# A change to a kernel

A Trainium2 kernel in raw Bass for eight cores. Each change is traced through the code before it is run; then its result is given, and at the end why.

## The reference

~~~python
import math
import jax, jax.numpy as jnp
from jax import lax
import numpy as np
D_MODEL = 1024
BATCH = 8
SEQ = 2048
DEPTH = 1
DEC_BATCH = 128
DEC_SEQ = 8
PAST_LEN = 16384
PAGE_SIZE = 128
D_MIX = D_MODEL
D_REC = D_MIX // 2
D_CONV = D_MIX - D_REC
H_REC = 4
DK = D_REC // H_REC
DV = D_REC // H_REC
CONV_W = 3
D_FF = 4 * D_MODEL
CHUNK = 64
N_MOD = 6
N_IN = 4 * D_REC + 3 * D_CONV
SPLITS = (D_REC, 2 * D_REC, 3 * D_REC, 4 * D_REC,
          4 * D_REC + D_CONV, 4 * D_REC + 2 * D_CONV)
EPS = 1e-6
kernel_name = "hymba_hgrn2_shortconv_adaln_step"
def rms_norm(x):
    xf = x.astype(jnp.float32)
    y = xf * lax.rsqrt(jnp.mean(xf * xf, axis=-1, keepdims=True) + EPS)
    return y.astype(x.dtype)
def hgrn2_chunked(q, k, logf, v, s0):
    b, l, h, dk = q.shape
    dv = v.shape[-1]
    c = math.gcd(l, CHUNK)
    n = l // c
    f32 = jnp.float32
    q = q.astype(f32).reshape(b, n, c, h, dk)
    k = k.astype(f32).reshape(b, n, c, h, dk)
    logf = logf.astype(f32).reshape(b, n, c, h, dk)
    v = v.astype(f32).reshape(b, n, c, h, dv)
    cum = jnp.cumsum(logf, axis=2)
    last = cum[:, :, -1:]
    q_dec = q * jnp.exp(cum)
    k_dec = k * jnp.exp(-cum)
    scores = jnp.einsum("bntHk,bnsHk->bnHts", q_dec, k_dec)
    causal = jnp.tril(jnp.ones((c, c), dtype=bool))
    scores = jnp.where(causal, scores, 0.0)
    o_intra = jnp.einsum("bnHts,bnsHv->bntHv", scores, v)
    k_end = k * jnp.exp(last - cum)
    upd = jnp.einsum("bnsHk,bnsHv->nbHkv", k_end, v)
    decay = jnp.exp(last[:, :, 0]).transpose(1, 0, 2, 3)
    def step(s, inp):
        d, u = inp
        return d[..., None] * s + u, s
    s_fin, s_prev = lax.scan(step, s0.astype(f32), (decay, upd))
    o_inter = jnp.einsum("bntHk,nbHkv->bntHv", q_dec, s_prev)
    o = (o_intra + o_inter).reshape(b, l, h, dv)
    return o, s_fin
def short_conv(u, buf, w):
    l = u.shape[1]
    full = jnp.concatenate([buf.astype(u.dtype), u], axis=1)
    y = w[0] * full[:, 0:l]
    for j in range(1, CONV_W):
        y = y + w[j] * full[:, j:j + l]
    return y, full[:, -(CONV_W - 1):]
def hybrid_layer(x, c, s_rec, s_conv, lb, w_ada, b_ada, w_in, w_conv, g_onorm,
                 w_out, w_up, w_down):
    bsz, l, _ = x.shape
    mod = jax.nn.silu(c) @ w_ada + b_ada
    sh1, sc1, g1, sh2, sc2, g2 = jnp.split(mod[:, None, :], N_MOD, axis=-1)
    h = rms_norm(x) * (1 + sc1) + sh1
    proj = h @ w_in
    q, fz, i, g, gb, gc, hv = jnp.split(proj, SPLITS, axis=-1)
    fz32 = fz.astype(jnp.float32).reshape(bsz, l, H_REC, DK)
    lb_h = lb.reshape(H_REC, DK)
    logf = jnp.log(lb_h + (1.0 - lb_h) * jax.nn.sigmoid(fz32))
    k = (1.0 - lb_h) * jax.nn.sigmoid(-fz32)
    o_rec, s_rec_new = hgrn2_chunked(q.reshape(bsz, l, H_REC, DK), k, logf,
                                     i.reshape(bsz, l, H_REC, DV), s_rec)
    o_rec = o_rec * lax.rsqrt(jnp.mean(o_rec * o_rec, axis=-1, keepdims=True) + EPS)
    o_rec = (o_rec.reshape(bsz, l, D_REC) * g_onorm).astype(x.dtype) * jax.nn.silu(g)
    y_conv, s_conv_new = short_conv(gc * hv, s_conv, w_conv)
    o_conv = gb * y_conv
    mix = jnp.concatenate([o_rec, o_conv], axis=-1) @ w_out
    x = x + g1 * mix
    h2 = rms_norm(x) * (1 + sc2) + sh2
    x = x + g2 * (jnp.square(jax.nn.relu(h2 @ w_up)) @ w_down)
    return x, s_rec_new.astype(s_rec.dtype), s_conv_new.astype(s_conv.dtype)
def setup_inputs(seed: int = 0) -> dict:
    key = jax.random.key(seed)
    ks = jax.random.split(key, 16)
    f32 = jnp.float32
    nrm = lambda k, shp, s: jax.random.normal(k, shp, f32) * s
    return {
        "x_prompt": nrm(ks[0], (BATCH, SEQ, D_MODEL), 1.0),
        "x_sample": nrm(ks[1], (DEC_BATCH, DEC_SEQ, D_MODEL), 1.0),
        "state_rec": nrm(ks[2], (DEPTH, DEC_BATCH, H_REC, DK, DV), 1.0),
        "state_conv": nrm(ks[3], (DEPTH, DEC_BATCH, CONV_W - 1, D_CONV), 1.0),
        "c_prompt": nrm(ks[4], (BATCH, D_MODEL), 1.0),
        "c_sample": nrm(ks[5], (DEC_BATCH, D_MODEL), 1.0),
        "lower_bounds": nrm(ks[6], (DEPTH + 1, D_REC), 0.1),
        "w_ada": nrm(ks[7], (DEPTH, D_MODEL, N_MOD * D_MODEL), 0.5 * D_MODEL ** -0.5),
        "b_ada": nrm(ks[8], (DEPTH, N_MOD * D_MODEL), 0.02),
        "w_in": nrm(ks[9], (DEPTH, D_MODEL, N_IN), D_MODEL ** -0.5),
        "w_conv": nrm(ks[10], (DEPTH, CONV_W, D_CONV), CONV_W ** -0.5),
        "g_onorm": 1.0 + nrm(ks[11], (DEPTH, D_REC), 0.02),
        "w_out": nrm(ks[12], (DEPTH, D_MIX, D_MODEL), D_MIX ** -0.5),
        "w_up": nrm(ks[13], (DEPTH, D_MODEL, D_FF), D_MODEL ** -0.5),
        "w_down": nrm(ks[14], (DEPTH, D_FF, D_MODEL), D_FF ** -0.5),
        "g_final": 1.0 + nrm(ks[15], (D_MODEL,), 0.02),
    }
def reference(x_prompt, x_sample, state_rec, state_conv, c_prompt, c_sample,
              lower_bounds, w_ada, b_ada, w_in, w_conv, g_onorm, w_out, w_up,
              w_down, g_final):
    lbs = jnp.cumsum(jax.nn.softmax(lower_bounds.astype(jnp.float32), axis=0), axis=0)
    xp, xs = x_prompt, x_sample
    rec_p, conv_p, rec_s, conv_s = [], [], [], []
    for layer in range(DEPTH):
        wl = (w_ada[layer], b_ada[layer], w_in[layer], w_conv[layer], g_onorm[layer],
              w_out[layer], w_up[layer], w_down[layer])
        s_rec0 = jnp.zeros((xp.shape[0], H_REC, DK, DV), state_rec.dtype)
        s_conv0 = jnp.zeros((xp.shape[0], CONV_W - 1, D_CONV), state_conv.dtype)
        xp, sr_p, sc_p = hybrid_layer(xp, c_prompt, s_rec0, s_conv0, lbs[layer], *wl)
        xs, sr_s, sc_s = hybrid_layer(xs, c_sample, state_rec[layer], state_conv[layer],
                                      lbs[layer], *wl)
        rec_p.append(sr_p)
        conv_p.append(sc_p)
        rec_s.append(sr_s)
        conv_s.append(sc_s)
    y_prompt = rms_norm(xp) * g_final
    y_sample = rms_norm(xs) * g_final
    new_rec_prompt = jnp.stack(rec_p)
    new_conv_prompt = jnp.stack(conv_p)
    new_rec_sample = jnp.stack(rec_s)
    new_conv_sample = jnp.stack(conv_s)
    return (y_prompt, y_sample, new_rec_prompt, new_conv_prompt, new_rec_sample, new_conv_sample)
~~~

## The kernel

This version passes the check below. Parts that the changes do not touch are left out, as marked.

~~~python
import heapq
import math
from contextlib import ExitStack
import numpy as np
import concourse.bass as bass
import concourse.mybir as mybir
from concourse.ap import AP
from concourse.bass_utils import run_bass_kernel_spmd
F32 = mybir.dt.float32
BF16 = mybir.dt.bfloat16
ALU = mybir.AluOpType
AF = mybir.ActivationFunctionType
EPS = 1e-6
NCORES = 8
CR8, CSL, NCF = 0, 16, 33
CI, CM64, CM8, NCD, CO, CS64, CS8, NCB_ = 0, 128, 256, 384, 384, 512, 1024, 1536
ENGS = ["pe", "act", "dve", "pool", "sp"]
class Buf:
    __slots__ = ("name", "w", "r", "rng", "group", "ov", "dram", "sub", "old")
    def __init__(self, name, rng=None, group=None):
        self.name = name
        self.w = None
        self.r = []
        self.rng = rng
        self.group = group
        self.ov = None
        self.sub = {}
        self.old = []
    def renew(self):
        self.r, self.sub, self.old = [], {}, [o for o in self.all() if o is not None]
    def all(self):
        return self.old + [self.w] + self.r + [o for w, r in self.sub.values() for o in [w] + r]
# ... lines 33 to 35 left out
class Prog:
    DMA_BW = 330.0
    HW_SHARE = 0.15
    SWDGE_DEPTH = 6
    LAT = {"pe": 200.0, "act": 180.0, "dve": 180.0, "pool": 200.0, "sp": 60.0}
    OWN = 190.0
    PE_SLACK = 300.0
    DMA_SLACK = 4000.0
    POOL_SLACK = 3000.0
    BANKS = ["B%d" % i for i in range(8)]
    CAPS = {"G": (2, 4), "M": (1, 2), "N": (0, 1), "U": (2, 3), "O": (1, 2), "D": (0, 1), "P": (0, 2), "X": (0, 8), "Y": (0, 1)}
    FIFO = "PXUN"
    def __init__(self, nc):
        self.nc = nc
        self.ops = []
        self.bufs = {}
        self.chans = {}
        self.base = 0
        self.swdge = []
        self.tenants = []
        self.vb_of = {}
    def bank(self, cls):
        k = len(self.tenants)
        name = "%s~%d" % (cls, k)
        self.bufs[name] = Buf(name)
        self.tenants.append((cls, name))
        self.vb_of[name] = k
        return k, name
    def buf(self, name, rng=None, group=None):
        assert name not in self.bufs, name
        x = self.bufs[name] = Buf(name, rng, group)
        return x
    def b(self, name):
        x = self.bufs.get(name)
        if x is None:
            x = self.bufs[name] = Buf(name)
        return x
    def overlaps(self, x):
        if x.ov is None:
            x.ov = []
            if x.rng is not None:
                for y in self.bufs.values():
                    if y is not x and y.rng is not None and y.rng[0] < x.rng[1] and x.rng[0] < y.rng[1]:
                        if x.group is None or x.group != y.group:
                            x.ov.append(y)
        return x.ov
    def op(self, eng, fn, r=(), w=(), cost=100.0, dma=None, prio=None):
        o = Op()
        o.eng, o.fn, o.cost, o.dma = eng, fn, cost, dma
        o.idx = len(self.ops)
        o.prio = self.base + o.idx if prio is None else prio
        o.signal = False
# ... lines 88 to 91 left out
        def add(d, raw):
            if d is None or d is o:
                return
            preds[d.idx] = preds.get(d.idx, False) or raw
        for x, s in reads:
            if s:
                add(x.sub[s][0] if s in x.sub and x.sub[s][0] is not None else x.w, True)
            else:
                add(x.w, True)
# ... lines 101 to 116 left out
        o.chan = None
        if dma is not None and eng == "pool":
            if len(self.swdge) >= self.SWDGE_DEPTH:
                o.preds.append((self.swdge[-self.SWDGE_DEPTH], True))
            self.swdge.append(o)
        if dma is not None:
            key = eng + ((":in:" + writes[0][0].name) if (writes and (writes[0][0].rng is not None or not reads)) else (":out:" + reads[0][0].name))
            o.chan = key
            self.chans.setdefault(key, 0)
# ... lines 126 to 132 left out
        for x, s in reads:
            if (x, s) not in writes and (x, "") not in writes:
                if s:
                    x.sub.setdefault(s, (None, []))[1].append(o)
# ... lines 137 to 140 left out
    def schedule(self):
        ops = self.ops
        succ = [[] for _ in ops]
        for o in ops:
            o.nleft = len(o.preds)
            o.est = 0.0
            for d, raw in o.preds:
# ... lines 148 to 153 left out
        ev = []
        left = [0] * len(self.tenants)
        members = [[] for _ in self.tenants]
        for o in ops:
            for v in o.vbs:
                left[v] += 1
                members[v].append(o)
        home = [None] * len(self.tenants)
        idle = list(self.BANKS)
        count = {c: 0 for c in self.CAPS}
        turn = {c: [v for v in reversed(range(len(self.tenants))) if self.tenants[v][0] == c] for c in self.CAPS}
        last_in = {}
        follow = []
        def room(o):
            for v in o.vbs:
                if home[v] is None:
                    c = self.tenants[v][0]
                    if c in self.FIFO and v != turn[c][len(turn[c]) - 1]:
                        return False
                    spare = len(idle) - sum(max(0, min(lo - count[k], len(turn[k]))) for k, (lo, hi) in self.CAPS.items() if k != c)
                    if count[c] >= self.CAPS[c][1] or (spare <= 0 if count[c] >= self.CAPS[c][0] else not idle):
                        return False
            return True
        def settle(o):
            for v in o.vbs:
                if home[v] is None:
                    home[v] = idle.pop(0)
                    turn[self.tenants[v][0]].remove(v)
                    count[self.tenants[v][0]] += 1
                    for d in members[last_in[home[v]]] if home[v] in last_in else ():
                        follow.append((o.idx, d.idx))
                    last_in[home[v]] = v
        S = {"seq": 0, "tq": 0.0, "win": 0, "wbusy": 0.0, "cold": True}
        def push(t, kind, o):
            S["seq"] += 1
            heapq.heappush(ev, (t, S["seq"], kind, o))
        def rates():
            hw = [k for k in ("sp", "act") if queue[k]]
            if queue["pool"]:
                r = {k: self.HW_SHARE / len(hw) for k in hw}
                r["pool"] = 1.0 - (self.HW_SHARE if hw else 0.0)
                return r
            return {k: 1.0 / len(hw) for k in hw}
        def next_fluid():
            r = rates()
            return S["tq"] + min(queue[k][0][1] / v for k, v in r.items()) if r else None
        def advance(to):
            while S["tq"] < to - 1e-9:
                r = rates()
                if not r:
                    S["tq"] = to
                    return
                step = min(min(queue[k][0][1] / v for k, v in r.items()), to - S["tq"])
                S["tq"] += step
                for k, v in r.items():
                    queue[k][0][1] -= v * step
                for k in r:
                    if queue[k][0][1] <= 1e-6:
# ... lines 212 to 214 left out
            def roll(to):
                while (S["win"] + 1) * 3413.0 <= to:
                    S["cold"] = S["wbusy"] < 0.5 * 3413.0
                    S["wbusy"] = 0.0
                    S["win"] += 1
# ... lines 220 to 229 left out
        def start(e, now):
            if busy[e]:
                return
            while late[e] and late[e][0][0] <= now + 1e-6:
                o = heapq.heappop(late[e])[2]
                heapq.heappush(ready[e], (o.prio, o.idx, o))
# ... lines 236 to 256 left out
        def finish(o, now):
# ... lines 258 to 261 left out
            for q in succ[o.idx]:
                if q.dma is not None and q.eng == "pool" and o.dma is None:
                    x = now + self.LAT[o.eng] + self.POOL_SLACK
                elif o.dma is not None:
# ... lines 266 to 281 left out
        while True:
            nf = next_fluid()
            if not ev and nf is None:
                break
            if not ev or (nf is not None and nf < ev[0][0]):
                advance(nf + 1e-9)
                continue
# ... lines 289 to 306 left out
            else:
                start(o.eng, t)
        stuck = {self.tenants[v][1]: left[v] for v in range(len(home)) if home[v] is not None and left[v] > 0}
        assert sum(len(v) for v in order.values()) == len(ops), ("banks held", stuck, len(idle))
        self.model_end = end
        return home, {e: [o.idx for o in order[e]] for e in ENGS}, follow
    def ordered(self, plan):
        for i, d in plan[2]:
            self.ops[i].preds.append((self.ops[d], False))
        return {e: [self.ops[i] for i in plan[1][e]] for e in ENGS}
    def emit(self, plan):
# ... lines 318 to 328 left out
        emitted = set()
        total = len(self.ops)
        while len(emitted) < total:
            moved = False
            for e in ENGS:
                while ptr[e] < len(order[e]):
                    o = order[e][ptr[e]]
                    if any(d.idx not in emitted for d, _ in o.preds):
# ... lines 337 to 339 left out
                    for d, raw in sorted(o.preds, key=lambda x: -pos[x[0].idx]):
                        if d.chan is not None:
                            key, val = d.chan, d.chn
                        else:
                            if d.eng == e and o.chan is None and e == "pe":
                                continue
                            key, val = d.eng, pos[d.idx] + 1
# ... lines 347 to 350 left out
                    for key in list(need):
                        val, d = need[key]
                        if any(k2 != key and d2.snap.get(key, 0) >= val for k2, (v2, d2) in need.items()):
                            del need[key]
                    for key, (val, d) in need.items():
# ... lines 356 to 372 left out
        with ExitStack() as es:
            esem = {e: es.enter_context(nc.semaphore("sem_" + e)) for e in ["pe", "act", "dve", "pool"]}
            csem = {}
            for i, c in enumerate(self.chans):
                csem[c] = es.enter_context(nc.semaphore("ch%d" % i))
# ... lines 378 to 400 left out
            def _(t):
                run("pe", t)
            @block.scalar
            def _(t):
                run("act", t)
            @block.vector
            def _(t):
                run("dve", t)
            @block.gpsimd
            def _(t):
                run("pool", t)
            @block.sync
            def _(t):
                run("sp", t)
def nfree(ap):
    n = 1
    for d in ap.shape[1:]:
        n *= d
    return n
def build_program():
    return assemble(assemble(None))
def assemble(plan):
    nc = bass.Bass("TRN2", target_bir_lowering=False)
    def din(name, shape):
        return nc.dram_tensor(name, shape, F32, kind="ExternalInput").ap()
    def dout(name, shape):
        return nc.dram_tensor(name, shape, F32, kind="ExternalOutput").ap()
# ... lines 428 to 435 left out
    x1_d = nc.dram_tensor("x1", [17, 128, 1024], F32, kind="Internal").ap()
    rows_d = nc.dram_tensor("rows", [2, 51, 1024], BF16, kind="Internal").ap()
    kv_d = nc.dram_tensor("kvs", [2, 128, 512], BF16, kind="Internal").ap()
    P = Prog(nc)
    es = ExitStack()
    es.enter_context(nc.allow_non_contiguous_dma(reason="small one-time strided vector loads / state rows"))
    def mm(specs, r, w, prio=None):
        specs = list(specs)
        def fn(e):
            ins = None
            for (o_, l_, r_, st, sp_) in specs:
                ins = e.matmul(o_, lhsT=l_, rhs=r_, start=st, stop=sp_, skip_group_check=True)
            return ins
        c = sum(max(nfree(s[2]) * 0.4167 + 2.5, 25.0) for s in specs)
        return P.op("pe", fn, r, w, c, prio=prio)
    def tr(specs, r, w, prio=None):
        specs = list(specs)
        def fn(e):
            ins = None
            for (o_, i_, id_) in specs:
                ins = e.transpose(out=o_, in_=i_, identity=id_)
            return ins
        return P.op("pe", fn, r, w, 56.0 * len(specs), prio=prio)
    def act(out, in_, func, r, w, scale=None, bias=None, accum=None, prio=None):
        kw = {}
# ... lines 461 to 471 left out
    def vec_cost(eng, ap, mode):
        n = nfree(ap)
        return (75.0 + n * 1.042 / mode) if eng == "dve" else (100.0 + n * 2.3)
    def tt(eng, out, in0, in1, op, r, w, prio=None, mode=1.0):
        return P.op(eng, lambda e: e.tensor_tensor(out=out, in0=in0, in1=in1, op=op), r, w, vec_cost(eng, out, mode), prio=prio)
    def ts(eng, out, in0, s1, s2, op0, op1, r, w, prio=None, mode=2.0):
        if op1 is None:
            f = lambda e: e.tensor_scalar(out=out, in0=in0, scalar1=s1, scalar2=None, op0=op0)
        else:
            f = lambda e: e.tensor_scalar(out=out, in0=in0, scalar1=s1, scalar2=s2, op0=op0, op1=op1)
        return P.op(eng, f, r, w, vec_cost(eng, out, mode), prio=prio)
    def stt(out, in0, scalar, in1, op0, op1, r, w, prio=None):
        return P.op("dve", lambda e: e.scalar_tensor_tensor(out=out, in0=in0, scalar=scalar, in1=in1, op0=op0, op1=op1),
                    r, w, vec_cost("dve", out, 1.0) + 45.0, prio=prio)
    def scan(out, d0, d1, r, w, prio=None):
        return P.op("dve", lambda e: e.tensor_tensor_scan(out=out, data0=d0, data1=d1, initial=0.0, op0=ALU.mult, op1=ALU.add),
                    r, w, vec_cost("dve", out, 0.5), prio=prio)
    def copy(eng, out, in_, r, w, prio=None):
        if eng == "act":
            return act(out, in_, AF.Copy, r, w, prio=prio)
        return P.op(eng, lambda e: e.tensor_copy(out=out, in_=in_), r, w, vec_cost(eng, out, 1.0), prio=prio)
    def memset(eng, ap, val, w):
        return P.op(eng, lambda e: e.memset(ap, val), [], w, 200.0)
    def dma(eng, out, in_, r, w, nbytes, prio=None, after=()):
        c = {"pool": 1000.0, "sp": 600.0, "act": 100.0}[eng]
        o = P.op(eng, lambda e: e.dma_start(out=out, in_=in_), r, w, c, dma=float(nbytes), prio=prio)
        o.preds += [(d, True) for d in after]
        return o
    at = {"p": 0}
    top = {"m": 0}
    def place(name, shape, dt=F32, offset=None):
        n = 1
        for d in shape[1:]:
            n *= d
        size = n * (4 if dt == F32 else 2)
        size = (size + 31) // 32 * 32
        if offset is None:
            offset = at["p"]
            at["p"] += size
        t = nc.alloc_sbuf_tensor_at(name, shape, dt, offset=SB0 + offset)
        return t, (offset, offset + size)
    def one(name, shape, dt=F32, offset=None):
        t, rg = place(name, shape, dt, offset)
        P.buf(name, rg)
        return t
    SB0 = (nc.sbuf_base + 63) // 64 * 64
    SBN = nc.sbuf_usable_end - SB0
    class Ring:
        def __init__(self, name, n, shape, dt=F32, offset=None):
            self.t, self.names, self.i = [], [], 0
            for k in range(n):
                t, rg = place("%s%d" % (name, k), shape, dt, offset)
                if offset is not None:
                    offset = rg[1]
                P.buf("%s%d" % (name, k), rg)
                self.t.append(t)
                self.names.append("%s%d" % (name, k))
            self.end = rg[1]
        def take(self):
            k = self.i % len(self.t)
            self.i += 1
            P.bufs[self.names[k]].renew()
            return self.t[k], self.names[k]
# ... lines 535 to 552 left out
    def mix_slot(i, offset=None):
        t, rg = place("mix%d" % i, [128, 8, 256], BF16, offset)
        for j in range(8):
            P.buf("mix%d_%d" % (i, j), (rg[0] + j * 512, rg[0] + (j + 1) * 512))
        mix.append(t)
# ... lines 558 to 580 left out
    WX = Ring("WX", 4, [128, 512], F32, offset=u0 + 16384)
# ... lines 582 to 598 left out
    WR = Ring("W", 9, [128, 512])
    class View(Ring):
        def __init__(self, items):
            self.t, self.names, self.i = [x[0] for x in items], [x[1] for x in items], 0
    wall = list(zip(WR.t, WR.names)) + list(zip(WX.t, WX.names))
    NBR = View(wall[0:2]); WT = View(wall[2:5]); WF = View(wall[5:9]); ER = View(wall[9:13])
# ... lines 605 to 607 left out
    xnR = Ring("xn", 2, [128, 1024])
    xrR = Ring("xr", 3, [128, 1024])
    xG = at["p"]
    Gp = one("Gp", [128, 1024]); Gs = one("Gs", [128, 1024])
    SR = Ring("S", 2, [128, 512], F32, offset=xG + 4096)
# ... lines 613 to 638 left out
    PSB = {n_: nc.alloc_psum_tensor(n_, [128, 512], F32) for n_ in Prog.BANKS}
    class Banks:
        def __init__(self, cls):
            self.cls = cls
        def take(self):
            k, n = P.bank(self.cls)
            return PSB[plan[0][k] if plan else "B0"], n
    GA, MR, NR, UR, OR, DR, PR, GB, YB = (Banks(c) for c in "GMNUODPXY")
# ... lines 647 to 649 left out
    def load_ada(j):
        t, n = (ada0R if j < 4 else adaR).take()
        ada_slot[j] = (t, n)
        dma("pool", flat(t), wada_d[j], [], [n], MB2)
    def load_in(j):
        dma("pool", flat(win[j]), win_d[j], [], [win_n[j]], MB2)
    def load_states():
        for q in range(2):
            dma("pool", flat(St[q]), srec_d[:, q * 4096:(q + 1) * 4096], [], [St_n[q]], MB2)
    def load_out(j):
        dma("pool", flat(wout[j]), wout_d[j], [], [wout_n[j]], MB2)
    def load_up(j):
        dma("pool", flat(wup[j]), wup_d[j], [], [wup_n[j]], MB2)
    def load_dn(j, after=()):
        dma("pool", flat(wdn[j]), wdn_d[j], [], [wdn_n[j]], MB2, after=after)
# ... lines 665 to 699 left out
    def gate_rows(bi, g, half, dst, dst_n):
# ... lines 701 to 718 left out
        dma("sp", rows_d[g][:, half * 512:(half + 1) * 512], dst, [dst_n], ["rows%d_%d" % (g, half)], 51 * 1024)
    def fetch_rows(g, buf):
        x, xn = buf
        v = x[:].bitcast(BF16)[0:51, 0:1024]
        dma("sp", v, rows_d[g], ["rows%d_0" % g, "rows%d_1" % g], [xn], 51 * 2048)
        return v, xn
    def spread(buf):
        x, xn = buf
        v = x[:].bitcast(BF16)[0:51, 0:128]
        copy("dve", v.rearrange("p (s t) -> p s t", t=8), selb[0:51, 1:17].unsqueeze(2).to_broadcast([51, 16, 8]), ["selb"], [xn])
        return v, xn
    def select(row, row_n, half, banks, sel=None):
        G, gn = (Gs, "Gs") if sel else (Gp, "Gp")
        bank, bn = banks.take()
        lhs, ln_ = sel if sel else (selb[0:51, 0:1].to_broadcast([51, 128]), "selb")
        mm([(bank[:, :], lhs, row, True, True)], [ln_, row_n], [bn])
        copy("act", G[:, half * 512:(half + 1) * 512], bank[:, :], [bn], ["%s#%d" % (gn, half)])
    def rstd(src, src_n, junk, junk_n):
        s_, sn = stR.take()
        act(junk, src, AF.Square, [src_n], [junk_n, sn], accum=s_[:])
        act(s_[:], s_[:], AF.Ln, [sn], [sn], scale=1.0 / 1024, bias=EPS)
        act(s_[:], s_[:], AF.Exp, [sn], [sn], scale=-0.5)
        return s_, sn
    def fetch(src_d, rdeps, ring=None, eng="act"):
        x, xn = (ring or xnR).take()
        dma(eng, x[:], src_d, rdeps, [xn], 128 * 4096)
        return x, xn
    def normed(src_d, rdeps, buf=None):
        x, xn = buf or fetch(src_d, rdeps)
        nb, nbn = NBR.take()
        nbv = nb[:].bitcast(BF16)
        s_, sn = rstd(x[:], xn, nbv, nbn)
        ts("dve", nbv, x[:], s_[:], None, ALU.mult, None, [xn, sn], [nbn])
        return nbv, nbn
# ... lines 753 to 788 left out
    def norm_first(ti):
        hi = (0, 2, 1)[ti]
        hcnt[0] += 1
        nbs = [normed(None, None, x) for x in xs_first[ti]]
        for jh in range(2):
            M, Mn = NR.take()
            Mb = M[:, :].bitcast(BF16)
            for b in range(2):
                tr([(Mb[:, j * 256 + b * 128:j * 256 + (b + 1) * 128], nbs[b][0][:, (jh * 4 + j) * 128:(jh * 4 + j + 1) * 128], ident)
                    for j in range(4)], [nbs[b][1], "cB"], [Mn])
            copy("act" if jh else "dve", nT[ti][:, jh * 4:(jh + 1) * 4, :], Mb[:, :].rearrange("p (j t) -> p j t", t=256), [Mn], ["nT%d#%d" % (ti, jh)])
        return hT[hi], "hT%d" % hi
    def load_first(ti):
        xs_first[ti] = [fetch(xp_d[(ti * 2 + b) * 128:(ti * 2 + b + 1) * 128, :], [], xeR if ti == 1 else None, "pool") for b in range(2)]
    def mod_first(ti, shift):
        h, hn = hs[ti]
        for jj in range(8):
            if shift:
                ts("dve", h[:, jj, :], nT[ti][:, jj, :], modT[:, 8 + jj, 0:1], modT[:, jj, 0:1], ALU.mult, ALU.add,
                   ["nT%d#%d" % (ti, jj // 4), "modT0#%d" % (jj // 4), "modT1#%d" % (jj // 4)], ["%s#%d" % (hn, jj)])
            else:
                ts("dve", h[:, jj, :], nT[ti][:, jj, :], modT[:, 8 + jj, 0:1], None, ALU.mult, None, ["nT%d#%d" % (ti, jj // 4), "modT1#%d" % (jj // 4)], ["%s#%d" % (hn, jj)])
    def shift_first():
        v = modT[:, 0:8, 0:1]
        copy("dve", shl[:, :, 0:1], v, ["modT0"], ["shl"])
        tt("dve", shl[:, :, 1:2], v, shl[:, :, 0:1], ALU.subtract, ["modT0", "shl"], ["shl"])
        bank, bn = DR.take()
        for hd in range(4):
            mm([(bank[:, hd * 2:hd * 2 + 2], win[1][:, k, hd * 128:(hd + 1) * 128], shl[:, k, :], k == 0, k == 7) for k in range(8)],
               [win_n[1], "shl"], [bn])
        copy("dve", cfe[:], bank[:, 0:8], [bn], ["cfe"])
        c3 = cfe[:].rearrange("p (h a) -> p h a", a=2)
        tt("dve", c3[:, :, 0:1], c3[:, :, 0:1], c3[:, :, 1:2], ALU.add, ["cfe"], ["cfe"])
        act(ecf[:], c3[:, :, 0:1].rearrange("p h a -> p (h a)"), AF.Exp, ["cfe"], ["ecf"], scale=-1.0)
    state = {"T": None, "dec": None, "uc": None, "mixi": 0}
    def proj(h, hn, blk, heads, TT):
        bank, bn = GA.take()
        for i, hd in enumerate(heads):
            mm([(bank[:, i * TT:(i + 1) * TT], win[blk][:, k, hd * 128:(hd + 1) * 128], h[:, k, 0:TT], k == 0, k == 7) for k in range(8)],
               [win_n[blk], hn], [bn])
        return bank, bn
    def mixer_tile(kind, ti, last, h, hn, xblk, mark=()):
        TT = 256 if kind == "p" else 128
        NB = TT // 128
        C = 64 if kind == "p" else 8
        NCH = TT // C
        NCB = 128 // C
        NH = 512 // TT
# ... lines 837 to 840 left out
        qd, nk, Eg = {}, {}, {}
        third = kind == "p" and ti == 2
        first = kind == "p" and ti < 2
        As = []
        for g, heads in enumerate(groups):
# ... lines 846 to 889 left out
        def hv(d, hd, a, b):
            g, i = hd // NH, hd % NH
            return d[g][0][:, i * TT + a:i * TT + b]
        def dn(d):
            return [d[g][1] for g in range(len(groups))]
        yield "Q"
        sg = {}
# ... lines 897 to 929 left out
            def inter(ci, sb, sbn):
                mm([(O[:, hd * 128 + ci * C:hd * 128 + (ci + 1) * C], sb[:, hd * 128:(hd + 1) * 128],
                     hv(qd, hd, t0 + ci * C, t0 + (ci + 1) * C), False, ci == NCB - 1) for hd in range(4)], [sbn] + dn(qd), [On])
            def bdec(dt_, c):
                return dt_[:, :, c:c + 1].to_broadcast([128, 4, 128])
# ... lines 935 to 981 left out
        for g, ccs in enumerate(groups):
# ... lines 983 to 1001 left out
            else:
                for i, cc in enumerate(ccs):
                    if i > 0 and i % 2 == 0:
                        ub, ubn = ubR.take()
                    uf = ub[:].rearrange("p a b -> p (a b)")
# ... lines 1007 to 1037 left out
        for b in range(NB):
            xr, xrn = xrR.take()
            src = xp_d[(ti * 2 + b) * 128:(ti * 2 + b + 1) * 128, :] if kind == "p" else xs_d[:, :]
            dma("sp", xr[:], src, [], [xrn], 128 * 4096, after=mark)
# ... lines 1042 to 1049 left out
    def fetch2(blk):
        return fetch(x1_d[blk], ["x1_%d" % blk], None, "sp")
    def norm2(blocks, h2T, pre, s0=0, got=()):
        for i, blk in enumerate(blocks):
            s = s0 + i
            x = got[i] if i < len(got) else fetch2(blk)
            if pre == "h2T0_":
                P.bufs[x[1]].w.slack = 14000.0
            nbv, nbn = normed(None, None, x)
            dst = h2T0[:, s, :, :] if pre == "h2T0_" else h2T[:, :, s * 128:(s + 1) * 128]
            if blk == SAMPLE:
                sample_mod(nbv, nbn, dst, pre + "%d" % s, 0, 16, 24, x)
                continue
            M, Mn = NR.take()
            Mb = M[:, :].bitcast(BF16)
            tr([(Mb[:, j * 128:(j + 1) * 128], nbv[:, j * 128:(j + 1) * 128], ident) for j in range(8)], [nbn, "cB"], [Mn, pre + "%d" % s])
            for j in range(8):
                ts("dve", dst[:, j, :], Mb[:, j * 128:(j + 1) * 128], modT[:, 24 + j, 0:1], modT[:, 16 + j, 0:1],
                   ALU.mult, ALU.add, [Mn, "modT2#%d" % (j // 4), "modT3#%d" % (j // 4)], [pre + "%d#%d" % (s, j)], mode=1.0)
    def up(blocks, h2T, pre, f0=0, f1=32):
        N = 128 * len(blocks)
        for fc in range(f0, f1):
            bank, bn = GB.take()
            if pre == "h2T0_":
                o3, rhs = bank[:, 0:N].rearrange("p (s t) -> p s t", t=128), lambda k: h2T0[:, :, k, :]
            else:
                o3, rhs = bank[:, 0:N], lambda k: h2T[:, k, 0:N]
            mm([(o3, wup[fc // 4][:, k, (fc % 4) * 128:(fc % 4 + 1) * 128], rhs(k), k == 0, k == 7) for k in range(8)],
               [wup_n[fc // 4]] + [pre + "%d" % s for s in range(len(blocks))], [bn])
            if pre == "h2T0_":
                act(bank[:, 0:N], bank[:, 0:N], AF.Relu, [bn], [bn])
                act(uT[:, fc, 0:N], bank[:, 0:N], AF.Square, [bn], ["uT%d" % fc])
                continue
            W, Wn = WB.take()
            act(W[:, 0:N], bank[:, 0:N], AF.Relu, [bn], [Wn])
            tt("dve", uT[:, fc, 0:N], W[:, 0:N], bank[:, 0:N], ALU.mult, [Wn, bn], ["uT%d" % fc])
            if states and fc % 8 == 4:
                state_step(states.pop(0))
    def state_step(ci):
        v3 = lambda t: t[:].rearrange("p (h v) -> p h v", v=128)
        S, Sn = SR.take()
        dma("sp", S[:], srec_d[:, ci * 512:(ci + 1) * 512], [], [Sn], 262144)
        ts("dve", kmS[:], kS[:], cF[:, CR8 + ci:CR8 + ci + 1], None, ALU.mult, None, ["kS", "cF"], ["kmS", "modT0", "modT1"], mode=1.0)
        U, Un = YB.take()
        mm([(U[:, hd * 128:(hd + 1) * 128], kmS[:, hd * 128:(hd + 1) * 128], vS[:, hd * 128:(hd + 1) * 128], True, True)
            for hd in range(4)], ["kmS", "vS"], [Un])
        tt("dve", S[:], S[:], U[:, :], ALU.subtract, [Sn, Un], [Sn])
        tt("pool", v3(S), v3(S), decS.t[0][:, :, ci:ci + 1].to_broadcast([128, 4, 128]), ALU.mult, [Sn, "decs0"], [Sn])
        dma("sp", recs_d[ci], S[:], [Sn], ["recs%d" % ci], 262144)
    def down(blocks, first):
        banks = {}
        xr = {}
        for s, blk in enumerate(blocks):
            xr[s] = xrR.take()
            dma("sp", xr[s][0][:], x1_d[blk], ["x1_%d" % blk], [xr[s][1]], 128 * 4096)
        def part(s, dh, a):
            bank, bn = banks[(s, dh)]
            mm([(bank[:, :], uT[:, a * 8 + k, s * 128:(s + 1) * 128], wdn[dh * 4 + a][:, k, :], a == 0 and k == 0, a == 3 and k == 7)
                for k in range(8)], ["uT%d" % (a * 8 + k) for k in range(8)] + [wdn_n[dh * 4 + a]], [bn])
        def evac(s, dh):
            bank, bn = banks[(s, dh)]
            G, gn = (Gs, "Gs") if blocks[s] == SAMPLE else (Gp, "Gp")
            W, Wn = WB.take()
            sl = slice(dh * 512, (dh + 1) * 512)
            x, xn = xr[s]
            tt("dve", W[:], bank[:, :], G[:, sl], ALU.mult, [bn, gn], [Wn])
            tt("pool", x[:, sl], x[:, sl], W[:], ALU.add, ["%s#%d" % (xn, dh), Wn], ["%s#%d" % (xn, dh)])
        def final(s):
            x, xn = xr[s]
            W, Wn = WB.take()
            s_, sn = rstd(x[:], xn, W[:].bitcast(BF16), Wn)
            stt(x[:], x[:], s_[:], gfin_b[:], ALU.mult, ALU.mult, [xn, sn, "gfin_b"], [xn])
            blk = blocks[s]
            dst = ys_d[:, :] if blk == SAMPLE else yp_d[blk * 128:(blk + 1) * 128, :]
            dma("sp", dst, x[:], [xn], ["y%d" % blk], 128 * 4096)
        def finish(s):
            x, xn = xr[s]
            sums = []
            pieces = [(0, 512, "pool"), (512, 768, "dve"), (768, 1024, "dve")]
            for c0, c1, eng in pieces:
                bank, bn = GB.take()
                dh, h0 = c0 // 512, c0 % 512
                for a in range(4):
                    mm([(bank[:, 0:c1 - c0], uT[:, a * 8 + k, s * 128:(s + 1) * 128], wdn[dh * 4 + a][:, k, h0:h0 + c1 - c0],
                         a == 0 and k == 0, a == 3 and k == 7) for k in range(8)],
                       ["uT%d" % (a * 8 + k) for k in range(8)] + [wdn_n[dh * 4 + a]], [bn])
                W, Wn = WB.take()
                tt("dve", W[:, 0:c1 - c0], bank[:, 0:c1 - c0], Gp[:, c0:c1], ALU.mult, [bn, "Gp"], [Wn])
                tt(eng, x[:, c0:c1], x[:, c0:c1], W[:, 0:c1 - c0], ALU.add, [xn + "#%d" % c0, Wn], [xn + "#%d" % c0])
                s_, sn = stR.take()
                act(W[:].bitcast(BF16)[:, 0:c1 - c0], x[:, c0:c1], AF.Square, [xn + "#%d" % c0], [Wn, sn], accum=s_[:])
                sums.append((s_, sn))
                if c1 < 1024:
                    tt("pool", x[:, c0:c1], x[:, c0:c1], gfin_b[:, c0:c1], ALU.mult, [xn + "#%d" % c0, "gfin_b"], [xn + "#%d" % c0])
            (a_, an), (b_, bn), (s_, sn) = sums
            tt("dve", a_[:], a_[:], b_[:], ALU.add, [an, bn], [an])
            ts("dve", a_[:], a_[:], 1.0 / 1024, EPS, ALU.mult, ALU.add, [an], [an])
            act(s_[:], s_[:], AF.Ln, [sn, an], [sn], scale=1.0 / 1024, bias=a_[:])
            act(s_[:], s_[:], AF.Exp, [sn], [sn], scale=-0.5)
            blk = blocks[s]
            rows = yp_d[blk * 128:(blk + 1) * 128, :]
            y, yn = xnR.take()
            stt(y[:, 768:1024], x[:, 768:1024], s_[:], gfin_b[:, 768:1024], ALU.mult, ALU.mult, [xn + "#768", sn, "gfin_b"], [yn + "#1"])
            ts("dve", y[:, 512:768], x[:, 512:768], s_[:], None, ALU.mult, None, [xn + "#512", sn], [yn + "#0"])
            z, zn = xnR.take()
            act(z[:, 0:512], x[:, 0:512], AF.Copy, [xn + "#0", sn], [zn], scale=s_[:])
            dma("act", rows[:, 0:512], z[:, 0:512], [zn], ["y%da" % blk], 128 * 2048)
            dma("sp", rows[:, 512:1024], y[:, 512:1024], [yn], ["y%db" % blk], 128 * 2048)
        if first:
            for dh in range(2):
                for s in range(len(blocks)):
                    banks[(s, dh)] = GB.take()
                for a in range(4):
                    for s in range(len(blocks)):
                        part(s, dh, a)
                for s in range(len(blocks)):
                    evac(s, dh)
            for s in range(len(blocks)):
                final(s)
        else:
            for s in range(len(blocks)):
                if blocks[s] == 15:
                    finish(s)
                    continue
                for dh in range(2):
                    banks[(s, dh)] = GB.take()
                    for a in range(4):
                        part(s, dh, a)
                    evac(s, dh)
                final(s)
    def keep():
        dma("sp", kS[:], kv_d[0], ["kvd0"], ["kS"], 131072)
        dma("sp", vS[:], kv_d[1], ["kvd1"], ["vS"], 131072)
        states.extend(range(16))
    SAMPLE = 16
    states = []
    tiles = [("p", 0), ("p", 1), ("p", 2), ("p", 3), ("s", 0), ("p", 4), ("p", 5), ("p", 6), ("p", 7)]
    hs = {}
    bgroups = [[0, 1, SAMPLE], [2, 3, 4], [5, 6, 7], [8, 9, 10], [11, 12, 13], [14, 15]]
    late = []
    def gen(n_):
        kind, ti = tiles[n_]
        return mixer_tile(kind, ti, kind == "p" and ti == 7, hs[n_][0], hs[n_][1], SAMPLE if kind == "s" else ti * 2, late if n_ < 3 else ())
    load_first(0)
    load_ada(2); load_ada(3)
    load_in(1)
    load_first(1)
    load_ada(0); load_ada(1)
    load_in(2)
    for n_ in range(2):
        hs[n_] = norm_first(n_)
    mod_block(2, True, 8, 8)
    mod_block(3, False, 8, 8)
    gs = [gen(0), gen(1)]
    def steps(ns, names):
        for step in names:
            for n_ in ns:
                assert next(gs[n_]) == step
    for n_ in range(2):
        mod_first(n_, False)
    steps((0, 1), "A")
    mod_block(0, True, 0, 0)
    mod_block(1, False, 0, 0)
    shift_first()
    for n_ in range(2):
        mod_first(n_, True)
    steps((0, 1), "FV")
    hs[2] = norm1(*tiles[2], eng="pool")
    for j in (0, 3, 5, 6, 4):
        load_in(j)
    gs.append(gen(2))
    steps((0, 1), "Q")
    steps((2,), "FVQ")
    steps((0, 1, 2), "G")
    late.append([o for o in P.ops if o.eng == "pe"][-1])
    copy("dve", selb[:], cF[:, CSL:CSL + 17], ["cF"], ["selb"])
    load_ada(4); load_ada(5)
    load_out(0)
    steps((0, 1, 2), "R")
    for half in range(2):
        gate_rows(4 + half, 0, half, grow[0:51, :], "grow")
        select(grow[0:51, :], "grow", half, DR)
    steps((0, 1), "CHB")
    load_out(1)
    hs[3] = norm1(*tiles[3])
    steps((2,), "CHB")
    rw = fetch_rows(0, xrR.take())
    sel = spread(WT.take())
    for half in range(2):
        select(rw[0][:, half * 512:(half + 1) * 512], rw[1], half, DR, sel)
    dma("sp", ucar[:].rearrange("p c t -> p (c t)"), scv_d[:, :], [], ["ucar"], 128 * 512, after=late)
    load_ada(6); load_ada(7)
    def late_mod(q):
        for i in range(2):
            mod_block(6 + 2 * q + i, i == 0, 24 + 8 * q, 16 + 8 * q)
    late_mod(0)
    load_ada(8); load_ada(9)
    for g_ in gs:
        for _ in g_:
            pass
    def walk():
        for n_ in range(3, 7):
            hs[n_ + 1] = norm1(*tiles[n_ + 1])
            for step in gen(n_):
                yield n_, step
            yield n_, None
        hs[8] = norm1(*tiles[8])
        g7, g8 = gen(7), gen(8)
        for n_, g, k in ((7, g7, 4), (8, g8, 4), (7, g7, 9), (8, g8, 9)):
            for _ in range(k):
                step = next(g, None)
                yield n_, step
                if step is None:
                    break
    for n_, step in walk():
            if n_ == 5 and step is None:
                load_up(0); load_up(1)
            if n_ == 3 and step == "F":
                late_mod(1)
                load_ada(10); load_ada(11)
            if n_ == 3 and step == "G":
                for half in range(2):
                    gate_rows(10 + half, 1, half, grow1[0:51, half * 512:(half + 1) * 512], "grow1#%d" % half)
                load_states()
            if step == "B" and n_ in (5, 6, 7):
                norm2(bgroups[0][n_ - 5:n_ - 4], None, "h2T0_", n_ - 5)
            if step == "R" and n_ + 1 == len(tiles):
                got = [fetch2(blk) for blk in bgroups[1][:2]]
            if step == "B" and n_ + 1 == len(tiles):
                for j in range(2, 8):
                    load_up(j)
                load_dn(0)
                load_dn(1)
    mixed = [[o for o in P.ops if o.eng == "pe"][-1]]
    for j in range(2, 8):
        load_dn(j, mixed)
    WB = WT = View(wall[2:6])
    rw = fetch_rows(1, WB.take())
    for n_, bl in enumerate(bgroups):
        if n_ == 0:
            up(bl, None, "h2T0_", 0, 12)
            norm2(bgroups[1], h2T, "h2T", 0, got)
            up(bl, None, "h2T0_", 12, 32)
            sel = spread(WB.take())
            for half in range(4):
                select(rw[0][:, half % 2 * 512:(half % 2 + 1) * 512], rw[1], half % 2, GB, sel if half > 1 else None)
            dma("sp", gfin_b[:], gfin_d.partition_broadcast(128), [], ["gfin_b"], 128 * 4096)
        else:
            if n_ == 1:
                keep()
            up(bl, h2T, "h2T")
        if 0 < n_ < len(bgroups) - 1:
            norm2(bgroups[n_ + 1], h2T, "h2T")
        down(bl, n_ == 0)
    if plan is None:
        es.close()
        return P.schedule()
    P.emit(plan)
    es.close()
    return nc
def _consts():
    cf = np.zeros((128, NCF), np.float32)
    p = np.arange(128)
    s_, t_ = p[:, None], p[None, :]
    cf[np.arange(51), CSL + np.arange(51) % 17] = 1
    for c in range(16):
        cf[:, CR8 + c] = (p // 8 == c)
    cb = np.zeros((128, NCD), np.float32)
    cb[:, CI:CI + 128] = np.eye(128, dtype=np.float32)
    cb[:, CM64:CM64 + 128] = -((s_ // 64 == t_ // 64) & (t_ >= s_)).astype(np.float32)
    cb[:, CM8:CM8 + 128] = -((s_ // 8 == t_ // 8) & (t_ >= s_)).astype(np.float32)
    return cf, cb
_CACHE = {}
def kernel(x_prompt, x_sample, state_rec, state_conv, c_prompt, c_sample, lower_bounds, w_ada, b_ada,
           w_in, w_conv, g_onorm, w_out, w_up, w_down, g_final):
    f = lambda a: np.ascontiguousarray(np.asarray(a, dtype=np.float32))
    x_prompt, x_sample, state_rec, state_conv = f(x_prompt), f(x_sample), f(state_rec), f(state_conv)
    c_prompt, c_sample = f(c_prompt), f(c_sample)
    if "nc" not in _CACHE:
        _CACHE["nc"] = build_program()
    nc = _CACHE["nc"]
    cf, cb = _consts()
    blk = lambda w: np.ascontiguousarray(f(w).reshape(8, 128, -1, 512).transpose(2, 1, 0, 3).reshape(-1, 128, 4096))
    wdn = f(w_down)[0].reshape(4, 8, 128, 2, 512).transpose(3, 0, 2, 1, 4).reshape(8, 128, 4096)
    ba = f(b_ada)[0]
    vecs = np.concatenate([ba.reshape(48, 128), f(lower_bounds).reshape(8, 128), f(w_conv)[0].reshape(12, 128), f(g_onorm)[0].reshape(4, 128)])
    shared = dict(w_ada=blk(w_ada[0]), w_in=blk(w_in[0]), w_out=blk(w_out[0]), w_up=blk(w_up[0]), w_down=np.ascontiguousarray(wdn),
                  vecs=np.ascontiguousarray(vecs.T),
                  g_final=f(g_final), constF=cf, constB=cb)
    in_maps = []
    for c in range(NCORES):
        m = dict(shared)
        m["xp"] = x_prompt[c]
        m["xs"] = np.ascontiguousarray(x_sample[16 * c:16 * (c + 1)].reshape(128, 1024))
        m["srec"] = np.ascontiguousarray(state_rec[0, 16 * c:16 * (c + 1)].transpose(2, 0, 1, 3).reshape(128, 8192))
        m["sconvT"] = np.ascontiguousarray(state_conv[0, 16 * c:16 * (c + 1)].reshape(32, 4, 128).transpose(2, 1, 0).reshape(128, 128))
        cc = np.concatenate([c_prompt[c:c + 1], c_sample[16 * c:16 * (c + 1)]], axis=0)
        m["ccT"] = np.ascontiguousarray(cc.reshape(17, 8, 128).transpose(2, 1, 0).reshape(128, 136))
        in_maps.append(m)
    res = run_bass_kernel_spmd(nc, in_maps, core_ids=list(range(NCORES)))
    R = res.results
    y_prompt = np.stack([R[c]["yp"] for c in range(NCORES)], axis=0)
    y_sample = np.concatenate([R[c]["ys"].reshape(16, 8, 1024) for c in range(NCORES)], axis=0)
    rec_p = np.stack([R[c]["recp"].reshape(128, 4, 128).transpose(1, 0, 2) for c in range(NCORES)], axis=0)[None]
    conv_p = np.stack([R[c]["convp"].reshape(128, 4, 2).transpose(2, 1, 0).reshape(2, 512) for c in range(NCORES)], axis=0)[None]
    rec_s = np.concatenate([R[c]["recs"].reshape(16, 128, 4, 128).transpose(0, 2, 1, 3) for c in range(NCORES)], axis=0)[None]
    conv_s = np.concatenate([R[c]["convs"].reshape(128, 4, 16, 2).transpose(2, 3, 1, 0).reshape(16, 2, 512) for c in range(NCORES)], axis=0)[None]
    return (y_prompt.astype(np.float32), y_sample.astype(np.float32), rec_p.astype(np.float32),
            conv_p.astype(np.float32), rec_s.astype(np.float32), conv_s.astype(np.float32))
~~~

## The check

Each version is built for the chip and then run in the instruction-level simulator with its race detector on. The run must end, and the outputs must be finite and agree with the reference within bounds. A version can fail by a data race, a semaphore race, a deadlock, NaN or inf, wrong values, a read of memory that it has not written, or a refusal by the build. The simulator fills memory that was never written with NaN and refuses most reads of bytes that still belong to an earlier tile. The race detector takes semaphore waits and drains, with what follows from them, as order. Queue order serves between TensorE's matmuls and transposes, except in the row-tile case below; on another engine it does not order a compute instruction's write after an earlier compute instruction's read, whatever the distance. It also counts as data races, when nothing orders them, two engines on one PSUM bank and 32-partition quadrant, reads included; two matmuls from different row tiles of one tiling mode into one bank and quadrant; and two Pool instructions in which different Q7 cores both read or both write the same 16 partitions, the cores being counted from each operand's start partition. A wait on an engine's compute instruction covers its earlier compute instructions. Most reads of SBUF or PSUM bytes last written under another tensor's name are refused, padding included.

## Change 1, to the kernel above

~~~diff
--- before.py
+++ after.py
@@ -1273,6 +1273,8 @@
                 load_states()
             if step == "B" and n_ in (5, 6, 7):
                 norm2(bgroups[0][n_ - 5:n_ - 4], None, "h2T0_", n_ - 5)
+            if step == "F" and n_ + 1 == len(tiles):
+                rw = fetch_rows(1, xrR.take())
             if step == "R" and n_ + 1 == len(tiles):
                 got = [fetch2(blk) for blk in bgroups[1][:2]]
             if step == "B" and n_ + 1 == len(tiles):
@@ -1284,7 +1286,6 @@
     for j in range(2, 8):
         load_dn(j, mixed)
     WB = WT = View(wall[2:6])
-    rw = fetch_rows(1, WB.take())
     for n_, bl in enumerate(bgroups):
         if n_ == 0:
             up(bl, None, "h2T0_", 0, 12)
~~~

### Trace

1. The diff, hunk by hunk.
 - Hunk 1 adds `rw = fetch_rows(1, xrR.take())` inside the `walk()` loop, at step "F" with `n_ + 1 == len(tiles)`. It touches ring `xrR` (3 slots of [128, 1024] fp32), DRAM `rows_d[1]` and names `rows1_0`, `rows1_1`.
 - Hunk 2 removes `rw = fetch_rows(1, WB.take())` after `WB = WT = View(wall[2:6])`. One take of the 4-slot `WB` view goes away. The reader `select(rw[0][:, ...], rw[1], ...)` is unchanged.

2. When does hunk 1 run? `tiles` has 9 entries, so the condition needs n_ = 8. In `walk()`, the tuple is `((7, g7, 4), (8, g8, 4), (7, g7, 9), (8, g8, 9))`. The step names are A, F, V, Q, G, R, C, H, B. Four steps give A, F, V, Q, so "F" of n_ = 8 comes once, in the second entry. At that point g7 stands at its "Q" yield and g8 at "F".

3. Is the source ready? `gate_rows(10 + half, 1, half, ...)` is traced at n_ == 3 and step "G" for half 0 and 1, and its printed DMA writes `rows_d[g]` under `rows1_0` and `rows1_1`. `fetch_rows` reads both names, so raw edges order the load after both stores. Closed.

4. Is the operand legal? The view is `x[:].bitcast(BF16)[0:51, 0:1024]`. An xr slot is 1024 fp32 = 4096 bytes per partition, or 2048 bf16 columns, and the view uses 2048 bytes. The load is an `sp` DMA bf16 to bf16, with no cast. A full-slot tensor serves as the matmul's moving operand at partition 0, as the first `rw` did with `xrR.take()`. SBUF grows by nothing.

5. Which slot is it? Earlier takes of `xrR`: tiles n_ = 0, 1, 2 take 2 each (6), the first `fetch_rows(0, xrR.take())` takes 1, n_ = 3 takes 2, n_ = 4 (sample, NB = 1) takes 1, n_ = 5 and 6 take 2 each. That is 14, so the new take has i = 14, slot 14 % 3 = 2, `xr2`.

6. Does `xr2` keep the rows until `select`? `take()` has no reservation: it returns `self.i % len(self.t)` and calls `renew()`. The loop `for b in range(NB): xr, xrn = xrR.take()` stands in `mixer_tile` after `yield "Q"`. Neither g7 nor g8 has reached it at step 2's moment, so all four of their takes follow:
 - n_ = 7, b = 0: i = 15, slot 0.
 - n_ = 7, b = 1: i = 16, slot 1.
 - n_ = 8, b = 0: i = 17, slot 2, the slot of `rw`.
 - n_ = 8, b = 1: i = 18, slot 0.
 On i = 17, `dma("sp", xr[:], src, [], [xrn], 128 * 4096, ...)` writes all of `xr2` with `xp_d` rows of block 14 (ti = 7). Even with the absolute count wrong, the third take after `rw` always meets its slot.

7. Does the reader come before that? `select` for `rw` is traced in the `bgroups` loop at n_ == 0, after `up(bl, None, "h2T0_", 12, 32)`, so after `walk()` is exhausted. Edges are built in trace order by name: `select` reads `xr2` and depends on its latest writers, belonging to tile 8's block. The scheduler cannot put it before them. The loss is therefore certain on every schedule, and it is ordered, so it is no race. No take of `xrR` restores the rows; `norm2` and `got` use `xnR`, and `down` comes later.

8. Is this a refusal or an unwritten read? The bytes are fully written by the block 14 load, under the same tensor `xr2`. Neither applies. No deadlock follows either: the fetch has only earlier predecessors and the later reload waits on it.

9. What does `select` compute? It reads fp32 words of block 14, residual or input, as bf16 pairs. Every word's low 16 bits become one bf16, whose exponent field is fp32 mantissa bits 14..7. For ordinary random fp32 data that field is all ones about once in 256. Of 51 × 1024 elements, 26112 are low halves, so about 100 are NaN or inf. The selector `lhs` holds 0s and 1s, and 0 × NaN is NaN, so one such element among 51 rows spoils its column for every output partition. A low-half column is hit with chance near 1 - (255/256)^51, about 18%. With 512 such columns, roughly 90 turn NaN in `Gp` and `Gs`.

10. Do they reach an output? `evac` multiplies the bank by `G[:, sl]` and adds the product into `x`; `rstd` then sums squares over the whole row, so every row of yp and ys that goes through them becomes NaN (block 15 goes through `finish`, which multiplies by `Gp` and sums squares in pieces). Other columns hold huge finite values, but NaN comes first.

11. The removed `WB.take()`: `spread(WB.take())` and `up`'s `WB.take()` shift by one slot, each with tracked names. `sel` is read by its selects before any further WB take. Closed.

12. Weighing: the single fault is ring reuse of `xr2` between fetch and use, certain by trace order. Plain wrong values would be the alternative if no all-ones exponent arose, which about 26000 chances make implausible. The forecast is NaN in the gate and the outputs.

Verdict before the run: it produces NaN or inf (chance of passing: 2 in 100).

### Result

The version produced NaN or inf.

~~~text
NonfiniteError: xr2_155 has 49 nan elements, 0.1876531862745098%
~~~

## Trying a fix

Steps 5 and 6 found this fault. The message's `xr2` is the slot that tile 8's first residual load rewrites. Its 49 NaN elements at 0.1877% mean 26112 elements, which is 51 × 512, the operand of one `select`. A repair must leave at most two `xrR` takes between fetch and use.

~~~diff
--- before.py
+++ after.py
@@ -1274,5 +1274,5 @@
             if step == "B" and n_ in (5, 6, 7):
                 norm2(bgroups[0][n_ - 5:n_ - 4], None, "h2T0_", n_ - 5)
-            if step == "F" and n_ + 1 == len(tiles):
+            if n_ == 7 and step is None:
                 rw = fetch_rows(1, xrR.take())
             if step == "R" and n_ + 1 == len(tiles):
~~~

At `(7, None)` tile 7 has taken slots 2 and 0, so the rows get i = 16, slot 1. Tile 8, still at "Q", then takes i = 17 and 18, slots 2 and 0. The takes in `down` are traced after all the selects, and the first load into slot 1 waits for them. The fetch still comes before tile 8's tail and still spares `WB`. A take of `xrR` in a left-out line, or a new stall in the bank plan, would spoil this; both look unlikely. Chance of passing: 90 in 100.

The patched version passed the check.

The run confirms that the rows survive when the fetch follows tile 7's end; it was not run on a chip. The patch cures the fault. It gives up the earlier trace position at "F", and the removed `WB` take stays removed. "still at "Q"" is a guess at left-out lines: `steps((2,), "FVQ")` suggests "G". "must leave at most two `xrR` takes" binds only a repair that stays in `xrR`.

## Why change 1 failed

The rule comes from the code: `take()` reserves nothing and hands out `self.i % len(self.t)`, so a take of the ring lets its next user replace the data, with valid dependencies. Before the change the fetch into `WB` stood directly before the `bgroups` loop, with no residual take of tile 7 or 8 behind it. A chip would be harmed too: the program itself orders the overwrite before the read (not run).

The trace in hindsight. The forecast was right. Steps 6 and 7 decided it. Step 9 expected about 100 bad elements over both halves, so about 51 in one half, close to the number reported.

Step 2 is not supported in "Four steps give A, F, V, Q" and in placing g7 at "Q". The printed code asserts an "A" step only for tiles 0 and 1, and `steps((2,), "FVQ")` asserts that tile 2 starts at "F". If tiles 7 and 8 start likewise, four steps give F, V, Q, G, and g7 stands at "G" when g8 reaches "F". The forecast does not change as long as the residual takes come later still, which the NaN in the failing version bears out.

Step 10 is false in "Other columns hold huge finite values": the high-half columns are fp32 words truncated to bf16, of ordinary size. The path through `evac` to the outputs was not reached, as the message already names `xr2`.

To carry over. When a fetch into a rotating ring is moved, or is given another ring, count the takes of that ring between the fetch and its last traced reader, following the interleaving of the generators; with three slots, the third later take replaces the data under valid dependencies.
